# A change to a kernel

A Trainium2 kernel in raw Bass. Each change is traced through the code before it is run; then its result is given, and at the end why.

## The inputs

From the reference program:

~~~python
D_MODEL = 1024
BATCH = 1
SEQ = 256
DEPTH = 2
N_A_LAYERS = DEPTH // 2
N_B_LAYERS = DEPTH - N_A_LAYERS
N_DENSE = (DEPTH + 1) // 2
N_MOE = DEPTH // 2
CONV_WIDTH = 3
ATT_GROUPS = ((128, 1), (512, 4), (2048, 16))
N_GROUPS = len(ATT_GROUPS)
HEAD_DIM = 64
HEADS_PER_GROUP = D_MODEL // 128
ATT_WIDTH = HEADS_PER_GROUP * HEAD_DIM
BLK = 128
D_FF = 11 * D_MODEL // 4
N_EXPERTS = 8
TOP_K = 2
D_EXPERT = 7 * D_MODEL // 2
ALPHA = (2.0 * DEPTH) ** 0.25
BETA = (8.0 * DEPTH) ** -0.25
LN_EPS = 1e-5
kernel_name = "hybrid_shortconv_dilatedattn_moe_deepnorm"
_drawn_inputs = setup_inputs
def setup_inputs(seed: int = 0) -> dict:
    key = jax.random.key(seed)
    ks = jax.random.split(key, 16)
    D = D_MODEL
    def nrm(k, shape, fan_in, scale=1.0):
        return jax.random.normal(k, shape, jnp.float32) * (scale * fan_in ** -0.5)
    return {
        'x': jax.random.normal(ks[0], (BATCH, SEQ, D), jnp.float32),
        'a_w_in': nrm(ks[1], (N_A_LAYERS, D, 3 * D), D),
        'a_conv': nrm(ks[2], (N_A_LAYERS, CONV_WIDTH, D), CONV_WIDTH),
        'a_w_out': nrm(ks[3], (N_A_LAYERS, D, D), D, BETA),
        'kv_w': nrm(ks[4], (D, N_GROUPS * 2 * ATT_WIDTH), D),
        'b_w_q': nrm(ks[5], (N_B_LAYERS, D, N_GROUPS * ATT_WIDTH), D),
        'b_w_o': nrm(ks[6], (N_B_LAYERS, ATT_WIDTH, D), ATT_WIDTH, BETA),
        'ffn_w_gate': nrm(ks[7], (N_DENSE, D, D_FF), D),
        'ffn_w_up': nrm(ks[8], (N_DENSE, D, D_FF), D),
        'ffn_w_down': nrm(ks[9], (N_DENSE, D_FF, D), D_FF, BETA),
        'moe_w_router': nrm(ks[10], (N_MOE, D, N_EXPERTS), D),
        'moe_w_gate': nrm(ks[11], (N_MOE, N_EXPERTS, D, D_EXPERT), D),
        'moe_w_up': nrm(ks[12], (N_MOE, N_EXPERTS, D, D_EXPERT), D),
        'moe_w_down': nrm(ks[13], (N_MOE, N_EXPERTS, D_EXPERT, D), D_EXPERT, BETA),
        'ln_g': 1.0 + 0.02 * jax.random.normal(ks[14], (DEPTH, 2, D), jnp.float32),
        'ln_b': 0.02 * jax.random.normal(ks[15], (DEPTH, 2, D), jnp.float32),
    }
def setup_inputs(seed=0):
    import zlib
    import numpy as np
    out = dict(_drawn_inputs(seed))
    spreads = {}
    factors = {}
    for name, (base, spread) in spreads.items():
        noise = np.random.default_rng([zlib.crc32(name.encode()), seed]).standard_normal(out[name].shape)
        drawn = base * np.exp(spread * noise) if base else spread * noise
        out[name] = __import__('jax').numpy.asarray(drawn.astype(out[name].dtype))
    for name, factor in factors.items():
        out[name] = (out[name] * factor).astype(out[name].dtype)
    return out
~~~

## The kernel

This version passes the check below. Parts that the changes do not touch are left out, as marked.

~~~python
from contextlib import ExitStack
import concourse.bass as bass
from concourse import mybir
F32 = mybir.dt.float32
F32R = mybir.dt.float32r
I32 = mybir.dt.int32
BF16 = mybir.dt.bfloat16
ALU = mybir.AluOpType
ACT = mybir.ActivationFunctionType
AX_X = mybir.AxisListType.X
P = 128
BANK = 512
# ... lines 13 to 18 left out
        self.eng, self.sem, self.n = eng, sem, 0
# ... lines 20 to 23 left out
def hybrid_trunk(nc, x, a_w_in, a_conv, a_w_out, kv_w, b_w_q, b_w_o, ffn_w_gate, ffn_w_up, ffn_w_down,
                 moe_w_router, moe_w_gate, moe_w_up, moe_w_down, ln_g, ln_b, tables, out):
    _, SEQ, D = x.shape
# ... lines 27 to 30 left out
    E = moe_w_gate.shape[1]
    FE = moe_w_gate.shape[3]
    CW = a_conv.shape[1]
    AW = b_w_o.shape[1]
    HD = 64
    H = AW // HD
    NG = b_w_q.shape[2] // AW
    TT = SEQ // P
    KD = D // P
    HALF = D // BANK
    CH = 512
    CT = CH // P
# ... lines 43 to 45 left out
    NCA = D // CH
    NFULL = F // CH
    assert F - NFULL * CH == QI
    NC = FE // CH
    assert NC * CH == FE and NC % 2 == 1
    PER_EXPERT = 6 * NC
    assert PER_EXPERT % RAW == 0 and RAW % SPLIT == 0
    SCALE = HD ** -0.5
    with ExitStack() as ctx:
        def sb(name, shape, dt=F32):
            return ctx.enter_context(nc.sbuf_tensor(name, shape, dt))
        def sem(name):
            return ctx.enter_context(nc.semaphore(name))
        raw = sb("raw", [P, RAW, ITEM])
        wh = sb("wh", [P, SPLIT, ITEM], F32R)
        wl = sb("wl", [P, SPLIT, ITEM], F32R)
        tok = sb("tok", [P, TT, D])
        chh = sb("chh", [P, KD, SEQ], F32R)
        chl = sb("chl", [P, KD, SEQ], F32R)
        parts = sb("parts", [P, 2, ITEM], F32R)
# ... lines 66 to 72 stand in the diff
        flag = sb("flag", [P, 1], I32)
        stats = sb("stats", [P, TT, HALF, 6])
        mv = sb("mv", [P, TT, 4])
        soft = sb("soft", [P, 2, 4])
        lg = sb("lg", [P, TT, E])
# ... lines 78 to 89 left out
        def view(size, fresh=False):
            if fresh:
                cut[0] = 0
            a = arena[:, cut[0]:cut[0] + size]
            cut[0] += size
            assert cut[0] <= 12288
            return a
        prow = arena[:, 12288 - P:]
# ... lines 98 to 102 left out
        mixh = parts[:, 0, :].rearrange("p (c t) -> p c t", c=KD)
        mixl = parts[:, 1, :].rearrange("p (c t) -> p c t", c=KD)
        chan = view(KD * SEQ, True).rearrange("p (c t) -> p c t", c=KD)
        sgd = view(CT * SEQ)
        hidh = parts[:, 0, 0:CT * SEQ].rearrange("p (c t) -> p c t", c=CT)
        hidl = parts[:, 1, 0:CT * SEQ].rearrange("p (c t) -> p c t", c=CT)
        NQ = NG * AW // P
# ... lines 110 to 116 stand in the diff
        view(KD * SEQ, True)
        pick = view(SEQ).rearrange("p (t s) -> p t s", t=TT)
        back = view(SEQ)
        sg = view(2 * CH).rearrange("p (b n) -> p b n", b=2)
        hid = view(CH)
# ... lines 122 to 128 left out
        ident = tab[:, 6, :]
        tri = tab[:, 7, :]
        slots = tab[:, 8, :]
        ps = ctx.enter_context(nc.psum_tensor("ps", [P, 8, BANK], F32))
        def banks(a, n):
            return ps[:, a:a + n, :].rearrange("p b n -> p (b n)")
# ... lines 135 to 137 left out
        pieces = sem("pieces")
        x_in, tab_in, par_in, gb_in, wr_in = (sem(n) for n in ("x_in", "tab_in", "par_in", "gb_in", "wr_in"))
        const_set = sem("const_set")
        dve_steps = sem("dve_steps")
        par_t, par_done = sem("par_t"), sem("par_done")
        conv_ok = sem("conv_ok")
        rank_ok = sem("rank_ok")
        xT_ps = sem("xT_ps")
        chan_a, chan_d = sem("chan_act"), sem("chan_dve")
        ch_high, ch_low = sem("ch_high"), sem("ch_low")
        gate_sb = sem("gate_sb")
        u_read = sem("u_read")
# ... lines 150 to 155 stand in the diff
        kq_ok, v_ok = sem("kq_ok"), sem("v_ok")
        sc_ps = sem("sc_ps")
        max_ok = sem("max_ok")
        exp_ok = sem("exp_ok")
        prob_ok = sem("prob_ok")
        pT_ps, pT_ok = sem("pT_ps"), sem("pT_ok")
# ... lines 162 to 179 left out
        x_d = x[0].rearrange("(t p) d -> p t d", p=P)
# ... lines 181 to 187 left out
        def as_rows(a):
            return a.rearrange("p (i n) -> p i n", i=2)
        total = [0]
        class Phase:
# ... lines 192 to 195 left out
            def done(self, k, rnd=0):
                return rnd * self.per + (self.start + k)
# ... lines 198 to 203 left out
        conv_w = Phase(6, NCA)
        conv_o = Phase(4)
        dense_0 = Phase(2)
        dense_w = Phase(6, NFULL - 1)
        dense_z = Phase(7)
        qkv_w = Phase(6, NG)
        att_o = Phase(2)
        ORDER = [("gate", 0), ("up", 0)]
# ... lines 212 to 214 left out
        expert_w = Phase(PER_EXPERT, 2 * E)
        AT = {what: 2 * n for n, what in enumerate(ORDER)}
        @block.sync
        def _(sp):
            def load(phase, k, view_, src, rnd=0):
                if not isinstance(rnd, int) or phase.done(k, rnd) >= RAW:
# ... lines 221 to 226 stand in the diff
                        load(conv_w, 2 * part + q, as_cols, cols(a_w_in[0], part * D + i * CH + q * QI), i)
            for q in range(4):
                load(conv_o, q, as_rows, rows(a_w_out[0], q * 2 * P))
# ... lines 230 to 255 left out
            def expert(j, e):
                wg, wu, wd = (w[0][bass.ds(e, 1)].rearrange("o a b -> (o a) b") for w in (moe_w_gate, moe_w_up, moe_w_down))
                for n, (part, c) in enumerate(ORDER):
                    for q in range(2):
                        if part == "down":
                            load(expert_w, 2 * n + q, as_rows, rows(wd, c * CH + q * 2 * P), j)
                        else:
                            load(expert_w, 2 * n + q, as_cols, cols(wg if part == "gate" else wu, c * CH + q * QI), j)
            with sp.Fori(0, E) as j:
                expert(j, j)
            sp.wait_ge(flag_ok, 1)
# ... lines 267 to 270 left out
            with sp.Else():
                sp.nop()
            for t in range(TT):
                sp.wait_ge(fin_ok, t + 1)
                sp.dma_start(out_d[:, t, :], res[:, t, :]).then_inc(stored, 16)
# ... lines 276 to 290 stand in the diff
                    pool.wait_ge(tok_ok, 2 * n)
                for v, vec in enumerate((ln_g, ln_b)):
                    pool.dma_start(gb[:, v, :], vec[n // 2, n % 2:n % 2 + 1, :].to_broadcast([P, D])).then_inc(gb_in, 16)
# ... lines 294 to 300 stand in the diff
                    pool.tensor_tensor(tok[:], tok[:], gb[:, v:v + 1, :].to_broadcast([P, TT, D]), op).then_inc(tok_ok, 1)
        @block.tensor
        def _(pe):
            def piece(phase, k, rnd=0):
                pe.wait_ge(low_ok, phase.done(k + 1, rnd))
                s = phase.split(k)
                return wh[:, s, :], wl[:, s, :]
            def product(out, stationary, moving, start, stop):
                sh, sl = stationary
                mh, ml = moving
# ... lines 311 to 322 stand in the diff
                    for i in range(QI // P):
                        o = banks(bank, 2)[:, (2 * q + i) * SEQ:(2 * q + i + 1) * SEQ]
                        c = slice(i * P, (i + 1) * P)
                        for k in range(KD):
# ... lines 327 to 354 stand in the diff
                pe.wait_ge(gate_sb, i * 2 + 2)
# ... lines 356 to 366 stand in the diff
            chan_cols(0, dense_0, (0, 1))
            hidT = (hidh, hidl)
            with pe.Fori(0, NFULL - 1) as i:
                chan_cols(2, dense_w, (0, 1), i)
# ... lines 371 to 385 stand in the diff
                chan_cols(2, qkv_w, (2, 3), g)
                pe.wait_ge(v_ok, g + 1)
                for q in range(2):
                    hi, lo = (as_cols(w) for w in piece(qkv_w, 4 + q, g))
# ... lines 390 to 394 left out
                    last.then_inc(pieces, 1)
                pe.wait_ge(kq_ok, g * 2 + 2)
            pe.wait_ge(v_ok, NG + 1)
# ... lines 398 to 409 left out
            def turn_probs(n):
                pair, t, h = units[n]
                pe.wait_ge(prob_ok, n + 1)
                if n >= 1:
                    pe.wait_ge(pT_ok, n)
                w = t + 1
# ... lines 416 to 422 stand in the diff
                pe.wait_ge(pT_ok, n + 1)
                m = n // 2
                if h == 0 and m >= 2:
                    pe.wait_ge(o_ok, m - 1)
                w = t + 1
                for g in range(NG):
                    for k in range(w):
                        j = g * w + k
                        c = g * AW + (2 * pair + h) * HD
                        last = pe.matmul(ps[HD * h:HD * h + HD, 6 + m % 2, 0:P], val[:, k, c:c + HD],
# ... lines 433 to 448 stand in the diff
                for k in range(KD):
                    last = pe.matmul(ps[:, 0, t * E:(t + 1) * E], chan[:, k, t * P:(t + 1) * P], wr[:, k, :],
                                     start=(k == 0), stop=(k == KD - 1))
# ... lines 452 to 457 left out
            pe.matmul(ps[:, 1, 2 * E:3 * E], ones[:], sel[:, 0:E, 1], start=False, stop=True).then_inc(rank_ps, 1)
# ... lines 459 to 465 left out
            def expert(j, rnd):
                def gate_up(c, part):
                    for q in range(2):
                        hi, lo = (as_cols(w) for w in piece(expert_w, AT[("gate", "up")[part], c] + q, j))
# ... lines 470 to 472 left out
                        last.then_inc(pieces, 1)
                def turn_hid(c):
                    pe.wait_ge(ehid, j * NC + c + 1)
                    for i in range(CT):
                        last = pe.transpose(ps[:, 6, i * P:(i + 1) * P], hid[:, i * P:(i + 1) * P], ident)
                    last.then_inc(ht_ps, 1)
                def down(c):
                    pe.wait_ge(ht_ok, j * NC + c + 1)
                    for q in range(2):
                        hi, lo = (as_rows(w) for w in piece(expert_w, AT["down", c] + q, j))
                        for i in range(2):
                            n = 2 * q + i
                            b = slice(n * P, (n + 1) * P)
                            for h in range(HALF):
                                d = slice(h * BANK, (h + 1) * BANK)
                                last = product(ps[:, 4 + h, :], (hTh[:, c % 2, b], hTl[:, c % 2, b]),
                                               (hi[:, i, d], lo[:, i, d]), c == 0 and n == 0, c == NC - 1 and n == CT - 1)
                        last.then_inc(pieces, 1)
                pe.wait_ge(xe_ok, j + 1 + rnd)
                for c in range(NC):
                    if c == 1:
                        pe.wait_ge(comb_ok, j * 2 + 1)
                    gate_up(c, 0)
# ... lines 496 to 512 stand in the diff
                pe.wait_ge(xe_ok, j + 2 + rnd)
                for t in range(TT):
                    for h in range(HALF):
                        last = pe.matmul(ps[:, 2 * t + h, :], back[:, t * P:(t + 1) * P], ye[:, h * BANK:(h + 1) * BANK],
# ... lines 517 to 534 left out
        def _(act):
            G, B = 0, 4 * KD
            def round_piece(phase, k, rnd=0):
                act.wait_ge(landed[phase.raw(k)], phase.landed(k, rnd))
# ... lines 539 to 570 stand in the diff
                round_piece(conv_w, 2, i)
                round_piece(conv_w, 3, i)
                act.wait_ge(pieces, conv_w.done(2, i))
                act.wait_ge(mixT_ok, i + 1)
                act.copy(gateB, banks(0, 2).rearrange("p (c t) -> p c t", c=CT)).then_inc(gate_sb, 1)
                round_piece(conv_w, 4, i)
                round_piece(conv_w, 5, i)
                act.wait_ge(pieces, conv_w.done(4, i))
                act.copy(gateC, banks(6, 2).rearrange("p (c t) -> p c t", c=CT)).then_inc(gate_sb, 1)
# ... lines 580 to 586 left out
            def silu_dense(i, width, done):
                act.wait_ge(pieces, done)
                if not isinstance(i, int) or i > 0:
                    act.wait_ge(hid_ok, i)
                act.activation(sgd[:, 0:width], banks(0, 2)[:, 0:width], ACT.Silu).then_inc(silu_ok, 1)
# ... lines 592 to 606 left out
            with act.Fori(0, NG) as g:
                round_piece(qkv_w, 2, g)
                round_piece(qkv_w, 3, g)
                act.wait_ge(pieces, qkv_w.done(2, g))
                act.copy(keyT[:, bass.ds(g * CT, CT), :], banks(0, 2).rearrange("p (c t) -> p c t", c=CT)).then_inc(kq_ok, 1)
                round_piece(qkv_w, 4, g)
                round_piece(qkv_w, 5, g)
                act.wait_ge(pieces, qkv_w.done(4, g))
                act.copy(qryT[:, bass.ds(g * CT, CT), :], banks(2, 2).rearrange("p (c t) -> p c t", c=CT)).then_inc(kq_ok, 1)
                round_piece(qkv_w, 6, g)
                round_piece(qkv_w, 7, g)
# ... lines 618 to 624 stand in the diff
                act.wait_ge(pT_ps, n + 1)
# ... lines 626 to 644 stand in the diff
                    if part == "down" and c < NC - 1 and n % 2 == 0:
                        silu(j, c + 1)
                        round_hid(j, c)
# ... lines 648 to 657 stand in the diff
                act.wait_ge(pieces, expert_w.done(AT["gate", c] + 2, j))
                act.activation(sg[:, c % 2, :], ps[:, 2 * (c % 2), :], ACT.Silu).then_inc(esilu, 1)
            def round_hid(j, c):
# ... lines 661 to 677 stand in the diff
            G, B, C = 0, 4 * KD, 8 * KD
            def rest_piece(phase, k, rnd=0):
                dve.wait_ge(high_ok, phase.done(k + 1, rnd))
# ... lines 681 to 702 stand in the diff
                    last = dve.bn_stats(stats[:, t, h, :], res[:, t, h * BANK:(h + 1) * BANK])
                chain.link(last)
                chain.link(dve.bn_aggr(mv[:, t, 0:2], stats[:, t, :, :]))
                dve.tensor_scalar(mv[:, t, 1:2], mv[:, t, 1:2], EPS, None, ALU.add).then_inc(var_ok, 1)
            def scales(n, t):
# ... lines 708 to 728 stand in the diff
            def taps(w, i, c):
                return pcol[:, bass.ds(i * CT + (C + w * KD + c), 1)]
            with dve.Fori(0, NCA) as i:
                for k in range(2, 8):
                    rest_piece(conv_w, k, i)
                dve.wait_ge(pieces, conv_w.done(6, i))
                dve.wait_ge(gate_sb, i * 2 + 2)
                dve.tensor_tensor(upad[:, :, CW - 1:], banks(2, 2).rearrange("p (c t) -> p c t", c=CT), gateC,
                                  ALU.mult).then_inc(u_read, 1)
# ... lines 738 to 741 left out
                for w in range(1, CW):
                    dve.wait_ge(conv_ok, i * CW + w)
# ... lines 744 to 747 left out
                dve.wait_ge(conv_ok, i * CW + CW)
                dve.tensor_tensor(conv, conv, gateB, ALU.mult).then_inc(msplit, 1)
                dve.wait_ge(msplit, i * 2 + 1)
                dve.tensor_copy(mixh[:, bass.ds(i * CT, CT), :], conv).then_inc(msplit, 1)
                dve.wait_ge(msplit, i * 2 + 2)
                dve.tensor_tensor(mixl[:, bass.ds(i * CT, CT), :], conv, mixh[:, bass.ds(i * CT, CT), :].bitcast(F32),
                                  ALU.subtract).then_inc(mixT_ok, 1)
            rest_piece(conv_o, 2)
# ... lines 756 to 762 stand in the diff
                flat = [a.rearrange("p c t -> p (c t)")[:, 0:w] for a in (hidh, hidl)]
                dve.tensor_tensor(sgd[:, 0:w], banks(2, 2)[:, 0:w], sgd[:, 0:w], ALU.mult).then_inc(hsplit, 1)
# ... lines 765 to 770 left out
            with dve.Fori(0, NFULL - 1) as i:
# ... lines 772 to 774 left out
                for k in range(4, 8):
                    rest_piece(dense_w, k, i)
            rest_piece(dense_z, 2)
            rest_piece(dense_z, 3)
            hidden(NFULL - 1, CT * SEQ, dense_z.done(2))
            for k in range(4, 8):
# ... lines 781 to 787 stand in the diff
                dve.wait_ge(pieces, qkv_w.done(6, g))
                dve.tensor_copy(val[:, :, bass.ds(g * AW, AW)], ps[:, 4:4 + TT, :]).then_inc(v_ok, 1)
            def maximum(n):
# ... lines 791 to 801 stand in the diff
            def divide(n):
# ... lines 803 to 809 stand in the diff
                t = m % TT
                c = slice(t * P, (t + 1) * P)
                src = ps[:, 6 + m % 2, 0:P]
# ... lines 813 to 826 stand in the diff
            for choice in range(2):
                chain.link(dve.tensor_reduce(top[:, choice, :], lg[:], AX_X, ALU.max))
                for t in range(TT):
                    last = dve.scalar_tensor_tensor(out=pr[:, t, :], in0=lg[:, t, :], scalar=top[:, choice, t:t + 1],
                                                    in1=prio[:], op0=ALU.is_equal, op1=ALU.mult)
# ... lines 832 to 842 left out
            dve.tensor_tensor(sel[:, 0:E, :], hot[:, 0, :, :].rearrange("p t e -> p e t"),
                              hot[:, 1, :, :].rearrange("p t e -> p e t"), ALU.add).then_inc(sel_ok, 1)
# ... lines 845 to 856 left out
            def picker(dst, e, values, done):
# ... lines 858 to 860 left out
                last.then_inc(done, 1)
# ... lines 862 to 865 left out
            dve.tensor_scalar(res[:], tok[:], ALPHA, None, ALU.mult).then_inc(comb_ok, 1)
            dve.engine_nop().then_inc(flag_ok, 1)
            def rest_xe(n):
# ... lines 869 to 875 stand in the diff
                                      ALU.subtract).then_inc(ht_ok, 1)
                def hidden(c):
# ... lines 878 to 884 stand in the diff
                        picker(pick, e + 1, sel, pick_ok)
                    if n % 2 == 0 and part == "down" and c < NC - 1:
                        rest_hid(c)
# ... lines 888 to 897 stand in the diff
                    dve.wait_ge(comb_ps, j * 2 + t + 1)
# ... lines 899 to 914 stand in the diff
                statistics(t)
            for t in range(TT):
                scales(3, t)
            dve.wait_ge(gb_in, 32 * 4)
            for t in range(TT):
                dve.wait_ge(norm_ok, TT * 3 + t + 1)
                chain.link(dve.tensor_tensor(res[:, t, :], tok[:, t, :], gb[:, 0, :], ALU.mult))
                dve.tensor_tensor(res[:, t, :], res[:, t, :], gb[:, 1, :], ALU.add).then_inc(fin_ok, 1)
# ... lines 923 to 938 left out
def kernel(**inputs):
# ... lines 940 to 949 left out
    tables = launch_tables(128, ((128, 1), (128, 4), (128, 16)))
# ... lines 951 to 956 left out
~~~

## The check

Each version is built for the chip and then run in the instruction-level simulator with its race detector on. The run must end, and the outputs must be finite and agree with the reference within bounds. A version can fail by a data race, a semaphore race, a deadlock, NaN or inf, wrong values, a read of memory that it has not written, or a refusal by the build. The simulator fills memory that was never written with NaN and refuses most reads of bytes that still belong to an earlier tile.

## Change 1, to the kernel above

~~~diff
--- before.py
+++ after.py
@@ -66,7 +66,8 @@
         res = sb("res", [P, TT, D])
         gb = sb("gb", [P, 2, D])
         tab = sb("tab", [P, 9, P])
-        pcol = sb("pcol", [P, P])
+        NPAR = (8 + CW) * KD
+        pcol = sb("pcol", [P, NPAR])
         zero = sb("zero", [P, BANK], BF16)
         ones = sb("ones", [P, P])
         wr = sb("wr", [P, KD, E])
@@ -110,7 +111,8 @@
         keyT = view(NQ * SEQ, True).rearrange("p (c t) -> p c t", c=NQ)
         qryT = view(NQ * SEQ).rearrange("p (c t) -> p c t", c=NQ)
         val = view(TT * NG * AW).rearrange("p (t n) -> p t n", t=TT)
-        masked = view(2 * NG * SEQ).rearrange("p (b n) -> p b n", b=2)
+        mask2 = view(2 * NG * SEQ).rearrange("p (b n) -> p b n", b=2)
+        masked = [mask2[:, 0, :], mask2[:, 1, :], res[:, 0, 0:NG * SEQ], res[:, 1, 0:NG * SEQ]]
         probT = view(2 * NG * SEQ).rearrange("p (b n) -> p b n", b=2)
         atth = parts[:, 0, 0:H // 2 * SEQ].rearrange("p (c t) -> p c t", c=H // 2)
         attl = parts[:, 1, 0:H // 2 * SEQ].rearrange("p (c t) -> p c t", c=H // 2)
@@ -150,6 +152,7 @@
         mixT_ok = sem("mixT_ok")
         res_ok = sem("res_ok")
         var_ok, dev_ok = sem("var_ok"), sem("dev_ok")
+        mix_first = sem("mix_first")
         norm_ok = sem("norm_ok")
         tok_ok = sem("tok_ok")
         silu_ok, hid_ok = sem("silu_ok"), sem("hid_ok")
@@ -221,6 +224,8 @@
                     sp.wait_ge(low_ok, phase.done(k + 1 - RAW, rnd))
                 s = phase.raw(k)
                 sp.dma_start(view_(raw[:, s, :]), src).then_inc(landed[s], 16)
+            sp.dma_start(tab[:], tables.rearrange("n p s -> p n s")).then_inc(tab_in, 16)
+            sp.dma_start(tok[:], x_d).then_inc(x_in, 16)
             for i in range(NCA):
                 for part in range(3):
                     for q in range(2):
@@ -276,15 +281,12 @@
             sp.wait_ge(stored, 16 * TT)
         @block.gpsimd
         def _(pool):
-            pool.dma_start(tok[:], x_d).then_inc(x_in, 16)
-            pool.dma_start(tab[:], tables.rearrange("n p s -> p n s")).then_inc(tab_in, 16)
-            pool.memset(prow, 0.0).then_inc(const_set, 1)
-            pool.memset(zero[:], 0.0).then_inc(const_set, 1)
-            pool.memset(ones[:], 1.0).then_inc(const_set, 1)
-            pool.wait_ge(const_set, 1)
             pool.dma_start(prow[0:4 * KD, :], ln_g.rearrange("l n (k p) -> (l n k) p", p=P)).then_inc(par_in, 16)
             pool.dma_start(prow[4 * KD:8 * KD, :], ln_b.rearrange("l n (k p) -> (l n k) p", p=P)).then_inc(par_in, 16)
             pool.dma_start(prow[8 * KD:(8 + CW) * KD, :], a_conv[0].rearrange("w (k p) -> (w k) p", p=P)).then_inc(par_in, 16)
+            pool.memset(zero[:], 0.0).then_inc(const_set, 1)
+            pool.memset(ones[:], 1.0).then_inc(const_set, 1)
+            pool.wait_ge(pieces, conv_w.done(2))
             pool.dma_start(wr[:], moe_w_router[0].rearrange("(k p) e -> p k e", p=P)).then_inc(wr_in, 16)
             for n in range(4):
                 if n:
@@ -294,7 +296,7 @@
                 if n == 3:
                     break
                 pool.wait_ge(gb_in, 32 * (n + 1))
-                pool.wait_ge(xT_ps, n + 2)
+                pool.wait_ge(xT_ps, TT * (n + 2))
                 for v, op in enumerate((ALU.mult, ALU.add)):
                     if v:
                         pool.wait_ge(tok_ok, 2 * n + 1)
@@ -311,12 +313,10 @@
                 pe.matmul(out, sh, mh, start=start, stop=False)
                 pe.matmul(out, sh, ml, start=False, stop=False)
                 return pe.matmul(out, sl, mh, start=False, stop=stop)
-            def turn_stream():
-                for t in range(TT):
-                    for k in range(KD):
-                        last = pe.transpose(banks(2, 4)[:, k * SEQ + t * P:k * SEQ + (t + 1) * P],
-                                            tok[:, t, k * P:(k + 1) * P], ident)
-                return last
+            def turn_stream(t):
+                for k in range(KD):
+                    last = pe.transpose(banks(2 + 2 * t, 2)[:, k * P:(k + 1) * P], tok[:, t, k * P:(k + 1) * P], ident)
+                last.then_inc(xT_ps, 1)
             def chan_cols(bank, phase, places, rnd=0):
                 for q, n in enumerate(places):
                     hi, lo = (as_cols(w) for w in piece(phase, n, rnd))
@@ -327,28 +327,40 @@
                             last = product(o, (hi[:, k, c], lo[:, k, c]), (chh[:, k, :], chl[:, k, :]),
                                            k == 0, k == KD - 1)
                     last.then_inc(pieces, 1)
-            def tok_rows(bank, phase, places, stationary, start, stop, rnd=0, first=0):
-                for q, n in enumerate(places):
-                    hi, lo = (as_rows(w) for w in piece(phase, n, rnd))
-                    for i in range(2):
-                        c = first + 2 * q + i
-                        for t in range(TT):
-                            rows_t = slice(t * P, (t + 1) * P)
-                            for h in range(HALF):
-                                cols_h = slice(h * BANK, (h + 1) * BANK)
-                                last = product(ps[:, bank + 2 * t + h, :],
-                                               [a[:, c, rows_t] for a in stationary],
-                                               (hi[:, i, cols_h], lo[:, i, cols_h]),
-                                               start and q == 0 and i == 0, stop and n == places[-1] and i == 1)
-                    last.then_inc(pieces, 1)
+            def tok_rows(phase, places, stationary, start, stop, rnd=0, first=0):
+                def part(w, q, i, t):
+                    c = slice(t * P, (t + 1) * P)
+                    for h in range(HALF):
+                        d = slice(h * BANK, (h + 1) * BANK)
+                        last = product(ps[:, 4 + 2 * t + h, :], [a[:, first + 2 * q + i, c] for a in stationary],
+                                       [a[:, i, d] for a in w], start and q == 0 and i == 0,
+                                       stop and q == len(places) - 1 and i == 1)
+                    return last
+                if not stop:
+                    for q, n in enumerate(places):
+                        w = [as_rows(a) for a in piece(phase, n, rnd)]
+                        for i in range(2):
+                            for t in range(TT):
+                                last = part(w, q, i, t)
+                        last.then_inc(pieces, 1)
+                    return
+                ws = [[as_rows(a) for a in piece(phase, n, rnd)] for n in places]
+                for t in range(TT):
+                    for q, w in enumerate(ws):
+                        for i in range(2):
+                            last = part(w, q, i, t)
+                        if t == TT - 1:
+                            last.then_inc(pieces, 1)
+                    if t == 0:
+                        last.then_inc(mix_first, 1)
             pe.wait_ge(tab_in, 16)
             pe.wait_ge(par_in, 48)
-            pe.wait_ge(const_set, 3)
-            pe.transpose(ps[:, 0, 0:P], prow, ident).then_inc(par_t, 1)
+            pe.transpose(ps[:, 0, 0:NPAR], prow[0:NPAR, :], ident[0:NPAR, 0:NPAR]).then_inc(par_t, 1)
             pe.wait_ge(x_in, 16)
-            turn_stream().then_inc(xT_ps, 1)
+            for t in range(TT):
+                turn_stream(t)
             pe.wait_ge(par_done, 1)
-            pe.wait_ge(ch_low, 2)
+            pe.wait_ge(ch_low, 2 * TT)
             with pe.Fori(0, NCA) as i:
                 for part, bank in enumerate((0, 6, 2)):
                     chan_cols(bank, conv_w, (2 * part, 2 * part + 1), i)
@@ -356,11 +368,12 @@
                 pe.wait_ge(u_read, i + 1)
             for i in range(NCA):
                 pe.wait_ge(mixT_ok, i + 2)
-                tok_rows(4, conv_o, (2 * i, 2 * i + 1), (mixh, mixl), i == 0, i == NCA - 1, first=i * CT)
+                tok_rows(conv_o, (2 * i, 2 * i + 1), (mixh, mixl), i == 0, i == NCA - 1, first=i * CT)
             def after_norm(n):
-                pe.wait_ge(norm_ok, TT * (n + 1))
-                turn_stream().then_inc(xT_ps, 1)
-                pe.wait_ge(ch_low, 2 * (n + 2))
+                for t in range(TT):
+                    pe.wait_ge(norm_ok, TT * n + t + 1)
+                    turn_stream(t)
+                pe.wait_ge(ch_low, 2 * TT * (n + 2))
             after_norm(0)
             for b in range(4):
                 pe.matmul(ps[:, 4 + b, :], zero[:, 0:P], zero[:], start=True, stop=False)
@@ -371,15 +384,15 @@
                 pe.wait_ge(silu_ok, i + 1)
                 chan_cols(0, dense_w, (2, 3), i)
                 pe.wait_ge(hid_ok, i + 1)
-                tok_rows(4, dense_w, (4, 5), hidT, False, False, i)
+                tok_rows(dense_w, (4, 5), hidT, False, False, i)
             chan_cols(2, dense_z, (0, 1))
             pe.wait_ge(silu_ok, NFULL)
             chan_cols(0, dense_z, (2,))
             pe.wait_ge(hid_ok, NFULL)
-            tok_rows(4, dense_z, (3, 4), hidT, False, False)
+            tok_rows(dense_z, (3, 4), hidT, False, False)
             chan_cols(2, dense_z, (5,))
             pe.wait_ge(hid_ok, NFULL + 1)
-            tok_rows(4, dense_z, (6,), hidT, False, True)
+            tok_rows(dense_z, (6,), hidT, False, True)
             after_norm(1)
             with pe.Fori(0, NG) as g:
                 chan_cols(0, qkv_w, (0, 1), g)
@@ -416,7 +429,7 @@
                 for g in range(NG):
                     for k in range(w):
                         m = g * w + k
-                        last = pe.transpose(banks(4, 2)[:, m * P:(m + 1) * P], masked[:, n % 2, m * P:(m + 1) * P], ident)
+                        last = pe.transpose(banks(4, 2)[:, m * P:(m + 1) * P], masked[n % 4][:, m * P:(m + 1) * P], ident)
                 last.then_inc(pT_ps, 1)
             def outputs(n):
                 pair, t, h = units[n]
@@ -433,16 +446,16 @@
                                          probT[:, n % 2, j * P:(j + 1) * P], start=(j == 0), stop=(j == NG * w - 1))
                 last.then_inc(o_ps, 1)
             N = len(units)
-            for n in range(N + 2):
+            for n in range(N + 3):
                 if n < N:
                     scores(n)
-                if 1 <= n <= N:
-                    turn_probs(n - 1)
-                if n >= 2:
-                    outputs(n - 2)
+                if 2 <= n < N + 2:
+                    turn_probs(n - 2)
+                if n >= 3:
+                    outputs(n - 3)
             pe.wait_ge(o_ok, H // 2 * TT)
             pe.wait_ge(max_ok, N)
-            tok_rows(0, att_o, (0, 1), (atth, attl), True, True)
+            tok_rows(att_o, (0, 1), (atth, attl), True, True)
             after_norm(2)
             pe.wait_ge(wr_in, 16)
             for t in range(TT):
@@ -496,17 +509,16 @@
                     if c:
                         turn_hid(c - 1)
                     gate_up(c, 1)
-                    if 0 < c < NC - 1:
+                    if c:
                         down(c - 1)
                     if c == 2:
                         pe.wait_ge(wsel_ok, j + 1)
                         for t in range(TT):
                             last = pe.transpose(ps[:, 7, t * P:(t + 1) * P], wsel[:, t, :], ident)
                         last.then_inc(wT_ps, 1)
+                turn_hid(NC - 1)
                 pe.wait_ge(pick_ok, j + 2 + rnd)
                 gather()
-                turn_hid(NC - 1)
-                down(NC - 2)
                 down(NC - 1)
                 pe.wait_ge(ye_ok, j * 2 + 2)
                 pe.wait_ge(wT_ok, j + 1)
@@ -539,32 +551,40 @@
                 if not isinstance(rnd, int) or phase.done(k, rnd) >= SPLIT:
                     act.wait_ge(pieces, phase.done(k + 1 - SPLIT, rnd))
                 act.copy(wh[:, phase.split(k), :], raw[:, phase.raw(k), :]).then_inc(high_ok, 1)
-            def chan_half(n):
-                src = banks(4, 2).rearrange("p (k t) -> p k t", t=SEQ)
-                act.wait_ge(xT_ps, n + 1)
+            def chan_tile(n, t):
+                c = slice(t * P, (t + 1) * P)
+                src = ps[:, 3 + 2 * t, :].rearrange("p (k t) -> p k t", t=P)
+                act.wait_ge(xT_ps, TT * n + t + 1)
                 if n == 0:
-                    act.copy(chan[:, 4:8, :], src).then_inc(chan_a, 1)
+                    act.copy(chan[:, 4:8, c], src).then_inc(chan_a, 1)
                 else:
                     for k in range(4, 8):
-                        c = (n - 1) * KD + k
-                        last = act.activation(chan[:, k, :], src[:, k - 4, :], ACT.Identity, scale=pcol[:, G + c:G + c + 1],
-                                              bias=pcol[:, B + c:B + c + 1])
+                        m = (n - 1) * KD + k
+                        last = act.activation(chan[:, k, c], src[:, k - 4, :], ACT.Identity, scale=pcol[:, G + m:G + m + 1],
+                                              bias=pcol[:, B + m:B + m + 1])
                     last.then_inc(chan_a, 1)
-                act.wait_ge(chan_a, n + 1)
-                act.copy(chh[:, 4:8, :], chan[:, 4:8, :]).then_inc(ch_high, 1)
-                act.wait_ge(chan_d, n + 1)
-                act.copy(chh[:, 0:4, :], chan[:, 0:4, :]).then_inc(ch_high, 1)
+                act.wait_ge(chan_a, TT * n + t + 1)
+                act.copy(chh[:, 4:8, c], chan[:, 4:8, c]).then_inc(ch_high, 1)
+            def round_dve_half(n, t):
+                c = slice(t * P, (t + 1) * P)
+                act.wait_ge(chan_d, TT * n + t + 1)
+                act.copy(chh[:, 0:4, c], chan[:, 0:4, c]).then_inc(ch_high, 1)
+            def scale_rows(n, t):
+                act.wait_ge(var_ok, TT * n + t + 1)
+                act.activation(mv[:, t, 2:3], mv[:, t, 1:2], ACT.Sqrt).then_inc(dev_ok, 1)
+                act.wait_ge(res_ok, TT * n + t + 1)
+                act.activation(tok[:, t, :], res[:, t, :], ACT.Identity, scale=mv[:, t, 2:3],
+                               bias=mv[:, t, 3:4]).then_inc(norm_ok, 1)
             def normalise(n):
-                for t in range(TT):
-                    act.wait_ge(var_ok, TT * n + t + 1)
-                    act.activation(mv[:, t, 2:3], mv[:, t, 1:2], ACT.Sqrt).then_inc(dev_ok, 1)
-                for t in range(TT):
-                    act.wait_ge(res_ok, TT * n + t + 1)
-                    act.activation(tok[:, t, :], res[:, t, :], ACT.Identity, scale=mv[:, t, 2:3],
-                                   bias=mv[:, t, 3:4]).then_inc(norm_ok, 1)
-                if n < 3:
-                    chan_half(n + 1)
-            chan_half(0)
+                scale_rows(n, 0)
+                chan_tile(n + 1, 0)
+                scale_rows(n, 1)
+                round_dve_half(n + 1, 0)
+                chan_tile(n + 1, 1)
+                round_dve_half(n + 1, 1)
+            for t in range(TT):
+                chan_tile(0, t)
+                round_dve_half(0, t)
             for k in range(2):
                 round_piece(conv_w, k)
             with act.Fori(0, NCA) as i:
@@ -618,7 +638,7 @@
             def exp_unit(n):
                 w = NG * ((n // 2 % 2) + 1) * P
                 act.wait_ge(max_ok, n + 1)
-                act.activation(masked[:, n % 2, 0:w], masked[:, n % 2, 0:w], ACT.Exp, scale=SCALE,
+                act.activation(masked[n % 4][:, 0:w], masked[n % 4][:, 0:w], ACT.Exp, scale=SCALE,
                                bias=soft[:, n % 2, 1:2], accum_out=soft[:, n % 2, 2:3]).then_inc(exp_ok, 1)
             def copy_probs(n):
                 w = NG * ((n // 2 % 2) + 1) * P
@@ -626,19 +646,21 @@
                 if n >= 2:
                     act.wait_ge(o_ps, n - 1)
                 act.copy(probT[:, n % 2, 0:w], banks(4, 2)[:, 0:w]).then_inc(pT_ok, 1)
-            for n in range(TT * H + 1):
+            round_piece(expert_w, 0)
+            for n in range(TT * H + 2):
                 if n < TT * H:
                     exp_unit(n)
-                if n >= 1:
-                    copy_probs(n - 1)
+                if n >= 2:
+                    copy_probs(n - 2)
             normalise(2)
+            round_piece(expert_w, 1)
             act.wait_ge(lgap_ok, 1)
             act.activation(gate2[:, 1, :], gate2[:, 0, :], ACT.Exp).then_inc(lexp_ok, 1)
             def round_xe(n):
                 act.wait_ge(xe_ps, n)
                 act.copy(xeh, banks(2, 2).rearrange("p (k s) -> p k s", k=KD)).then_inc(xe_high, 1)
-            def expert(j, rnd):
-                for n in range(PER_EXPERT):
+            def expert(j, rnd, last=False):
+                for n in range(2, PER_EXPERT):
                     part, c = ORDER[n // 2]
                     if n == AT["gate", 1]:
                         silu(j, 0)
@@ -648,10 +670,12 @@
                     if n == AT["down", 2]:
                         act.wait_ge(wT_ps, j + 1)
                         act.copy(back, ps[:, 7, 0:SEQ]).then_inc(wT_ok, 1)
-                    if n == AT["down", NC - 1] + 1:
-                        round_xe(j + 2 + rnd)
-                        round_hid(j, NC - 1)
                     round_piece(expert_w, n, j)
+                round_hid(j, NC - 1)
+                round_xe(j + 2 + rnd)
+                if not last:
+                    for n in range(2):
+                        round_piece(expert_w, PER_EXPERT + n, j)
                 act.wait_ge(pieces, expert_w.done(PER_EXPERT, j))
                 act.copy(ye[:, 0:BANK], ps[:, 4, :]).then_inc(ye_ok, 1)
             def silu(j, c):
@@ -661,17 +685,22 @@
                 act.wait_ge(ht_ps, j * NC + c + 1)
                 act.copy(hTh[:, c % 2, :], ps[:, 6, :]).then_inc(ht_high, 1)
             round_xe(1)
-            with act.Fori(0, E) as j:
+            with act.Fori(0, E - 1) as j:
                 expert(j, 0)
+            expert(E - 1, 0, last=True)
             act.wait_ge(flag_ok, 1)
             over = act.value_load(flag[0:1, 0:1], min_val=0, max_val=1)
             with act.If(over > 0):
+                for n in range(2):
+                    round_piece(expert_w, n, E)
                 round_xe(E + 2)
-                with act.Fori(E, 2 * E) as j:
+                with act.Fori(E, 2 * E - 1) as j:
                     expert(j, 1)
+                expert(2 * E - 1, 1, last=True)
             with act.Else():
                 act.nop()
-            normalise(3)
+            for t in range(TT):
+                scale_rows(3, t)
         @block.vector
         def _(dve):
             chain = Chain(dve, dve_steps)
@@ -681,22 +710,23 @@
                 s = phase.split(k)
                 dve.tensor_tensor(wl[:, s, :], raw[:, phase.raw(k), :], wh[:, s, :].bitcast(F32),
                                   ALU.subtract).then_inc(low_ok, 1)
-            def chan_half(n):
-                dve.wait_ge(xT_ps, n + 1)
-                src = banks(2, 2).rearrange("p (k t) -> p k t", t=SEQ)
+            def chan_tile(n, t):
+                c = slice(t * P, (t + 1) * P)
+                src = ps[:, 2 + 2 * t, :].rearrange("p (k t) -> p k t", t=P)
+                dve.wait_ge(xT_ps, TT * n + t + 1)
                 if n == 0:
-                    dve.tensor_copy(chan[:, 0:4, :], src).then_inc(chan_d, 1)
+                    dve.tensor_copy(chan[:, 0:4, c], src).then_inc(chan_d, 1)
                 else:
                     for k in range(4):
-                        c = (n - 1) * KD + k
-                        last = dve.tensor_scalar(chan[:, k, :], src[:, k, :], pcol[:, G + c:G + c + 1],
-                                                 pcol[:, B + c:B + c + 1], ALU.mult, ALU.add)
+                        m = (n - 1) * KD + k
+                        last = dve.tensor_scalar(chan[:, k, c], src[:, k, :], pcol[:, G + m:G + m + 1],
+                                                 pcol[:, B + m:B + m + 1], ALU.mult, ALU.add)
                     last.then_inc(chan_d, 1)
                 for m, half in enumerate((slice(4, 8), slice(0, 4))):
-                    dve.wait_ge(ch_high, 2 * n + m + 1)
+                    dve.wait_ge(ch_high, TT * 2 * n + 2 * t + m + 1)
                     if m:
-                        dve.wait_ge(chan_d, n + 1)
-                    dve.tensor_tensor(chl[:, half, :], chan[:, half, :], chh[:, half, :].bitcast(F32),
+                        dve.wait_ge(chan_d, TT * n + t + 1)
+                    dve.tensor_tensor(chl[:, half, c], chan[:, half, c], chh[:, half, c].bitcast(F32),
                                       ALU.subtract).then_inc(ch_low, 1)
             def statistics(t):
                 for h in range(HALF):
@@ -708,21 +738,25 @@
                 dve.wait_ge(dev_ok, TT * n + t + 1)
                 chain.link(dve.reciprocal(mv[:, t, 2:3], mv[:, t, 2:3]))
                 dve.tensor_scalar(mv[:, t, 3:4], mv[:, t, 0:1], mv[:, t, 2:3], -1.0, ALU.mult, ALU.mult).then_inc(res_ok, 1)
-            def residual(n, bank, done):
-                dve.wait_ge(pieces, done)
+            def residual(n, done):
                 if n:
                     dve.wait_ge(tok_ok, 2 * n)
                 for t in range(TT):
+                    if t:
+                        dve.wait_ge(pieces, done)
+                    else:
+                        dve.wait_ge(mix_first, n + 1)
                     chain.link(dve.scalar_tensor_tensor(out=res[:, t, :], in0=tok[:, t, :], scalar=ALPHA,
-                                                        in1=banks(bank + 2 * t, 2), op0=ALU.mult, op1=ALU.add))
+                                                        in1=banks(4 + 2 * t, 2), op0=ALU.mult, op1=ALU.add))
                     statistics(t)
+                    scales(n, t)
                 for t in range(TT):
-                    scales(n, t)
-                chan_half(n + 1)
+                    chan_tile(n + 1, t)
             dve.memset(upad[:, :, 0:CW - 1], 0.0).then_inc(mixT_ok, 1)
             dve.wait_ge(par_t, 1)
-            dve.tensor_copy(pcol[:], ps[:, 0, 0:P]).then_inc(par_done, 1)
-            chan_half(0)
+            dve.tensor_copy(pcol[:], ps[:, 0, 0:NPAR]).then_inc(par_done, 1)
+            for t in range(TT):
+                chan_tile(0, t)
             dve.memset(soft[:], 0.0).then_inc(v_ok, 1)
             for k in range(2):
                 rest_piece(conv_w, k)
@@ -756,7 +790,7 @@
             rest_piece(conv_o, 3)
             rest_piece(dense_0, 0)
             rest_piece(dense_0, 1)
-            residual(0, 4, conv_o.done(4))
+            residual(0, conv_o.done(4))
             def hidden(i, w, done):
                 dve.wait_ge(silu_ok, i + 1)
                 dve.wait_ge(pieces, done)
@@ -781,7 +815,7 @@
                 rest_piece(dense_z, k)
             hidden(NFULL, QI // P * SEQ, dense_z.done(6))
             rest_piece(dense_z, 8)
-            residual(1, 4, dense_z.done(7))
+            residual(1, dense_z.done(7))
             with dve.Fori(0, NG) as g:
                 for k in range(2, 8):
                     rest_piece(qkv_w, k, g)
@@ -791,11 +825,11 @@
                 t = n // 2 % 2
                 w = (t + 1) * P
                 dve.wait_ge(sc_ps, n + 1)
-                if n >= 2:
-                    dve.wait_ge(pT_ps, n - 1)
+                if n >= 4:
+                    dve.wait_ge(pT_ps, n - 3)
                 src = banks(2 * (n % 2), 2)[:, 0:NG * SEQ].rearrange("p (g k) -> p g k", g=NG)[:, :, 0:w]
                 m = (masks if t else masks[:, :, 1:2, :]).rearrange("p g k s -> p g (k s)") if t else masks[:, :, 1, :]
-                dst = masked[:, n % 2, 0:NG * w].rearrange("p (g k) -> p g k", g=NG)
+                dst = masked[n % 4][:, 0:NG * w].rearrange("p (g k) -> p g k", g=NG)
                 chain.link(dve.tensor_tensor_reduce(out=dst, in0=src, in1=m, scale=1.0, scalar=-3.0e38,
                                                     op0=ALU.add, op1=ALU.max, accum_out=soft[:, n % 2, 0:1]))
                 dve.tensor_scalar(soft[:, n % 2, 1:2], soft[:, n % 2, 0:1], -SCALE, None, ALU.mult).then_inc(max_ok, 1)
@@ -803,7 +837,7 @@
                 w = NG * ((n // 2 % 2) + 1) * P
                 dve.wait_ge(exp_ok, n + 1)
                 chain.link(dve.reciprocal(soft[:, n % 2, 3:4], soft[:, n % 2, 2:3]))
-                dve.tensor_scalar(masked[:, n % 2, 0:w], masked[:, n % 2, 0:w], soft[:, n % 2, 3:4], None,
+                dve.tensor_scalar(masked[n % 4][:, 0:w], masked[n % 4][:, 0:w], soft[:, n % 2, 3:4], None,
                                   ALU.mult).then_inc(prob_ok, 1)
             def keep_outputs(m):
                 dve.wait_ge(o_ps, 2 * m + 2)
@@ -813,14 +847,16 @@
                 chain.link(dve.tensor_copy(atth[:, m // TT, c], src))
                 dve.tensor_tensor(attl[:, m // TT, c], src, atth[:, m // TT, c].bitcast(F32), ALU.subtract).then_inc(o_ok, 1)
             N = H * TT
-            for n in range(N + 3):
+            rest_piece(expert_w, 0)
+            for n in range(N + 4):
                 if n < N:
                     maximum(n)
                 if 1 <= n <= N:
                     divide(n - 1)
-                if n >= 3 and (n - 3) % 2 == 1:
-                    keep_outputs((n - 3) // 2)
-            residual(2, 0, att_o.done(2))
+                if n >= 4 and (n - 4) % 2 == 1:
+                    keep_outputs((n - 4) // 2)
+            residual(2, att_o.done(2))
+            rest_piece(expert_w, 1)
             dve.wait_ge(log_ps, 1)
             dve.tensor_copy(lg[:], ps[:, 0, 0:TT * E].rearrange("p (t e) -> p t e", t=TT))
             chain.link(dve.tensor_scalar(prio[:], slots[:, 0:E], -1.0, float(P), ALU.mult, ALU.add))
@@ -869,7 +905,7 @@
                 dve.wait_ge(xe_high, n)
                 dve.tensor_tensor(xel, banks(2, 2).rearrange("p (k s) -> p k s", k=KD), xeh.bitcast(F32),
                                   ALU.subtract).then_inc(xe_ok, 1)
-            def expert(j, e, rnd):
+            def expert(j, e, rnd, last=False):
                 def rest_hid(c):
                     dve.wait_ge(ht_high, j * NC + c + 1)
                     dve.tensor_tensor(hTl[:, c % 2, :], ps[:, 6, :], hTh[:, c % 2, :].bitcast(F32),
@@ -878,7 +914,7 @@
                     dve.wait_ge(esilu, j * NC + c + 1)
                     dve.wait_ge(pieces, expert_w.done(AT["up", c] + 2, j))
                     dve.tensor_tensor(hid, ps[:, 2 * (c % 2) + 1, :], sg[:, c % 2, :], ALU.mult).then_inc(ehid, 1)
-                for n in range(PER_EXPERT):
+                for n in range(2, PER_EXPERT):
                     part, c = ORDER[n // 2]
                     if n == 3:
                         picker(wsel, e, comb, wsel_ok)
@@ -888,10 +924,12 @@
                     for h in range(NC):
                         if n == AT["up", h] + 4:
                             hidden(h)
-                    if n == AT["down", NC - 1] + 1:
-                        rest_xe(j + 2 + rnd)
-                        rest_hid(NC - 1)
                     rest_piece(expert_w, n, j)
+                rest_hid(NC - 1)
+                rest_xe(j + 2 + rnd)
+                if not last:
+                    for n in range(2):
+                        rest_piece(expert_w, PER_EXPERT + n, j)
                 dve.wait_ge(pieces, expert_w.done(PER_EXPERT, j))
                 dve.tensor_copy(ye[:, BANK:D], ps[:, 5, :]).then_inc(ye_ok, 1)
                 for t in range(TT):
@@ -899,16 +937,20 @@
                     dve.tensor_tensor(res[:, t, :], banks(2 * t, 2), res[:, t, :], ALU.add).then_inc(comb_ok, 1)
                 dve.wait_ge(comb_ok, j * 2 + 3)
             rest_xe(1)
-            with dve.Fori(0, E) as j:
+            with dve.Fori(0, E - 1) as j:
                 expert(j, j, 0)
+            expert(E - 1, E - 1, 0, last=True)
             over = dve.value_load(flag[0:1, 0:1], min_val=0, max_val=1)
             with dve.If(over > 0):
                 dve.tensor_scalar(rank[:], rank[:], -float(P), None, ALU.add).then_inc(rank_ok, 1)
                 dve.wait_ge(rank_ok, 1)
                 picker(pick, 0, sel, pick_ok)
+                for n in range(2):
+                    rest_piece(expert_w, n, E)
                 rest_xe(E + 2)
-                with dve.Fori(E, 2 * E) as j:
+                with dve.Fori(E, 2 * E - 1) as j:
                     expert(j, j - E, 1)
+                expert(2 * E - 1, E - 1, 1, last=True)
             with dve.Else():
                 dve.nop()
             for t in range(TT):
~~~

### Trace

1. Hunks in order.
 - `pcol` narrows to NPAR = (8+3)*8 = 88 columns.
 - `masked` becomes four slots, two of them in `res`.
 - New semaphore `mix_first`.
 - `tab` and `tok` loads move from gpsimd to sync.
 - On gpsimd, the `prow` memset goes and the `zero` and `ones` memsets follow the parameter DMAs. Both the queue's own `const_set` wait and the PE's `pe.wait_ge(const_set, 3)` are gone. A wait on `pieces` precedes the `wr` load, and the `xT_ps` wait is scaled by TT.
 - PE: `turn_stream(t)` per tile (banks 2+2t, 3+2t); `tok_rows` fixed at banks 4 to 7, tile by tile when `stop`; attention skew deepened by one; `down(c-1)` at every nonzero c, and `gather` placed before `down(NC - 1)`.
 - ACT and DVE: halves per token tile, `scales` inside the residual loop, expert pieces 0 and 1 rounded ahead, last expert peeled.

2. Parameters. The three DMAs fill `prow` rows 0:32, 32:64 and 64:88. The transpose reads `prow[0:NPAR, :]`, exactly 88 rows, with an 88 by 88 identity, into 88 columns of bank 0. `pe.wait_ge(par_in, 48)` covers all three, so losing the memset leaves no unwritten row read. The highest `pcol` column used is C + w*KD + c = 64+16+7 = 87, in range.

3. Removed waits. `pe.wait_ge(const_set, 3)` had ordered three memsets before everything on the PE. The `prow` one no longer exists. `zero` and `ones` are still written by `pool.memset(...)`, each incrementing `const_set`, now to a total of 2. Does another line carry the order to their readers?

4. First reader of `zero`: after `after_norm(0)`, `pe.matmul(ps[:, 4 + b, :], zero[:, 0:P], zero[:], start=True, stop=False)`. The PE's earlier waits are `tab_in`, `par_in`, `x_in`, `par_done`, `ch_low`, `low_ok`, `gate_sb`, `u_read`, `mixT_ok` and `norm_ok`. This stretch of the PE stream is printed in full.
 - `tab_in` and `x_in` now come from sync DMAs.
 - `par_in` comes from gpsimd DMAs issued before the memsets; their completion says nothing about later instructions on that queue.
 - `low_ok`, `ch_low`, `u_read`, `mixT_ok` and `par_done` come from DVE; `gate_sb` and `norm_ok` come from ACT.

5. Is there an indirect path through DVE or ACT? `residual(0, ...)` skips `tok_ok` because of `if n:`. The gpsimd engine's own later outputs are `wr_in` (waited after `after_norm(2)`), `gb_in` (DVE waits for it at the very end) and `tok_ok` (first needed in `residual(1, ...)`, after the zero matmuls). `pool.wait_ge(pieces, conv_w.done(2))` makes gpsimd wait for PE, the wrong direction. So no printed chain leads from the `zero` memset to that PE read. A few ACT and DVE lines in the convolution are unprinted; nothing printed names `const_set` there. The Trainium skill's overview says engines run in parallel and synchronise only through semaphores. This is an unordered write and read of SBUF, however early the memset normally runs.

6. `ones` is read at ranking. By then PE has waited on `norm_ok` of the second and third norms, downstream of DVE's `tok_ok` waits, which follow the memset in gpsimd order. That access is ordered.

7. Stream tiles. `turn_stream(0)` fills banks 2 and 3, `turn_stream(1)` banks 4 and 5; DVE reads the even and ACT the odd bank of each. After norm 0, banks 4 and 5 held the tile 0 mix. PE waits for the second `norm_ok`, which lies after DVE read banks 4 to 7. `ch_low` >= 2*TT*2 = 8 then covers both readers before the zero matmuls touch bank 4. Closed.

8. Residual. `mix_first` rises at conv_o, dense_z and att_o to 1, 2, 3, matching `n + 1`. DVE reads banks 4, 5 while PE writes 6, 7, which are different banks. DVE tile 0 waits for `dev_ok` 1; ACT's `scale_rows(n, 0)` gives it after `var_ok` 1. ACT then waits in `chan_tile(n+1, 0)` for PE, which needs only `norm_ok` 1 after finishing `tok_rows`. No cycle. The ACT `ch_high` order (upper 0, lower 0, upper 1, lower 1) matches DVE's counts 2t+1, 2t+2.

9. Attention, N = 16. `maximum(n)` waits for `pT_ps` n-3, so unit n-4 has left slot n%4. At n = 4 this is 1, from `turn_probs(0)` in PE trip 2. `soft[:, n % 2, :]` is reused after `divide(n-2)`, which waited for `exp_ok` n-1. Last `keep_outputs`: n = 19 gives m = 7. PE trip 2m+3 needs `o_ok` m-1, met by DVE trip 2m+1, which needs PE only through trip 2m+1. Slots in `res` are 768 columns of 1024. `residual(2)` overwrites them only after `mix_first` 3, past every transpose of them.

10. Experts. NC = 7, PER_EXPERT = 42. `turn_hid(6)` needs `ehid` 7, issued by DVE at n = AT["up", 6]+4 before its tail. `gather` writes banks 2 and 3, last read for c = 5, and `turn_hid(5)` already waited for that; c = 6 uses banks 0 and 1. ACT and DVE then handle hidden 6 before xe, though PE emits turn, gather, down. Down 6 needs `ht_ok` 7, and DVE gives that first, so nothing circles. SPLIT is in an unprinted line, so the early expert piece 0 cannot be fully closed; the asserts allow 3, under which it needs only qkv pieces done.

11. Weighing. Attention, residual and expert changes hold on printed lines. The removed `const_set` wait leaves `zero` written by gpsimd and read by PE with no ordering, on every schedule. The forecast is a data race reported at the zero matmuls before the dense layer. The remaining doubt is an unprinted wait.

Verdict before the run: it fails with a data race (chance of passing: 8 in 100).

### Result

The version failed with a data race.

~~~text
RaceCondition: Single-core race (core 0)
READ(zero) without proper synchronization with prior op WRITE(zero) which is Pool instruction #8, but this READ is only synchronized with Pool instructions through #4.
Prior Instruction I-813 :  PL Memset out=[dt.bfloat16@zero_set:[[512, 128], [1, 512]]] mode=Const constant=0  update:S[const_set]++1
Current Instruction I-1311 :  PE Matmult wait:S[ch_low]>=8 out=[dt.float32@ps_set+2048:[[4096, 128], [1, 512]]] in=[dt.bfloat16@zero_set:[[512, 128], [1, 512]], dt.bfloat16@zero_set:[[512, 128], [1, 128]]] start_tensor_calc=True stop_tensor_calc=False tile_size=(128, 128) tile_position=(0, 0) 
~~~

## Trying a fix

Steps 3 to 5 found it: Pool #8 is the `zero` memset (I-813), PE's I-1311 reads it, and its `ch_low` wait reaches Pool only through #4. PE needs a `const_set` wait for 2, the remaining memsets; at the first reader it also covers `ones`.

~~~diff
--- before.py
+++ after.py
@@ -376,4 +376,5 @@
                 pe.wait_ge(ch_low, 2 * TT * (n + 2))
             after_norm(0)
+            pe.wait_ge(const_set, 2)
             for b in range(4):
                 pe.matmul(ps[:, 4 + b, :], zero[:, 0:P], zero[:], start=True, stop=False)
~~~

Both memsets increment `const_set` once, so its total is 2 and a wait for 2 covers `zero` and `ones` before either is read. Neither memset waits for PE, so the wait closes no cycle, and the early start stays as changed. The risk left is a second fault behind the first: the deeper attention skew, the peeled experts, or the early rounding of expert piece 0 if the unprinted SPLIT is 2. The printed counts favour passing. Chance of passing: 83 in 100.

The patched version passed the check.

The run confirms that ordering both memsets before the zero matmuls clears the reported race and that no other fault shows in the simulator; the patched version was not run on a chip. The patch cures the fault. Its count also takes in `ones`, which step 6 found already ordered, so there it repeats an order. The wait could also stand beside `pe.wait_ge(par_in, 48)`, but would then hold back the parameter transpose too.

## Why change 1 failed

The rule that decides the case is in the Trainium skill's overview: engines run in parallel, and only a semaphore orders one engine's write before another's read. In the passing kernel, `pe.wait_ge(const_set, 3)` near the start of the PE stream protected every later read of `zero`.

A chip has the same missing order: a late memset would let products of stale bytes into banks 4 to 7, onto which the dense products accumulate with `start` false. The memset is issued early, so actual corruption is probably rare; not run.

The trace in hindsight. Steps 3 to 5 decided it, and they hold: the removed wait, the first reader of `zero`, and the search for an indirect path through `par_in`, `ch_low` and `tok_ok`. Step 7's 2·TT·2 is the count of 8 that the message shows.

Step 5 left open unprinted convolution lines; the message settles that none carries the order. Step 10 rested on left-out lines for `gather` and on an assumed SPLIT of 3, and step 9 on the unprinted order of `units`. The patched version keeps those parts and closes these doubts for the simulator only. The trace named no second fault, and the run showed none.

To carry over. When a wait is removed, for instance because one of the writes that it counted has gone, list every write that it counted and that remains. For each, find the wait, or the chain of waits through other engines, that still orders it before its first reader on each other engine; a wait on DMAs that the writing engine issued earlier does not cover a later memset.
